# A change to a kernel

A Trainium2 kernel in raw Bass. Each change is traced through the code before it is run; then its result is given, and at the end why.

## The inputs

From the reference program:

~~~python
D_MODEL = 1024
BATCH = 1
SEQ = 512
DEPTH = 2
N_MIXERS = 2
EPS = 1e-6
POOL_WINDOWS = (2, 4, 8, 16)
N_POOL_GROUPS = len(POOL_WINDOWS)
POOL_GROUP_DIM = D_MODEL // N_POOL_GROUPS
HEAD_DIM = 64
N_HEADS = D_MODEL // HEAD_DIM
D_ATTN = N_HEADS * HEAD_DIM
ATTN_PATTERNS = ((128, 1), (512, 4), (2048, 16))
N_ATTN_GROUPS = len(ATTN_PATTERNS)
HEAD_GROUPS = tuple(N_HEADS // N_ATTN_GROUPS + (1 if g < N_HEADS % N_ATTN_GROUPS else 0) for g in range(N_ATTN_GROUPS))
ROPE_THETA = 10000.0
D_FF = -(-8 * D_MODEL // (3 * 256)) * 256
N_POOL_LAYERS = (DEPTH + 1) // 2
N_ATTN_LAYERS = DEPTH // 2
NEG_INF = -1e30
MIX_WIDTH = D_MODEL
SGU_CHUNK = 128
SGU_WIDTH = MIX_WIDTH // 2
SGU_GROUPS = 4
SGU_GROUP_DIM = SGU_WIDTH // SGU_GROUPS
ATT_WIDTH = MIX_WIDTH - SGU_WIDTH
ATT_HEAD_DIM = 64
ATT_HEADS = ATT_WIDTH // ATT_HEAD_DIM
IDX_HEADS = 4
IDX_HEAD_DIM = 64
TOPK_MAX = 256
ROPE_THETA_2 = 500000.0
ROPE_FRACTION = 4
D_FF_2 = 2816
Q_BLOCK = 128
RMS_EPS = 1e-6
def setup_inputs(seed=0):
    out = dict(first_inputs(seed))
    for name, value in second_inputs(seed + 1).items():
        if name != "x":
            out[name + "_2"] = value
    return out
def setup_inputs(seed=0):
    import zlib
    import numpy as np
    out = dict(_drawn_inputs(seed))
    spreads = {}
    factors = {'ada_b_2': 3.999,
     'norm_ffn1_2': 8.0,
     'norm_mix_2': 6.584,
     'sgu_b_2': 8.0,
     'norm_ffn2_2': 8.0,
     'final_norm_2': 2.73}
    for name, (base, spread) in spreads.items():
        noise = np.random.default_rng([zlib.crc32(name.encode()), seed]).standard_normal(out[name].shape)
        drawn = base * np.exp(spread * noise) if base else spread * noise
        out[name] = __import__('jax').numpy.asarray(drawn.astype(out[name].dtype))
    for name, factor in factors.items():
        out[name] = (out[name] * factor).astype(out[name].dtype)
    return out
~~~

## The kernel

This version passes the check below. Parts that the changes do not touch are left out, as marked.

~~~python
from contextlib import ExitStack
import numpy as np
import concourse.bass as bass
from concourse import mybir
P = 128
S = 512
D = 1024
KC = D // P
NB = S // P
DFF = 2816
NF = DFF // P
HD = 64
EPS = 1e-6
NEG = -1e30
TAKEN = -3e38
SLAB = 1024
RAW = 4
# ... lines 18 to 20 left out
FR = mybir.dt.float32r
# ... lines 22 to 24 left out
AX_X = mybir.AxisListType.X
# ... lines 26 to 29 left out
IDX_HEADS = 4
N_MOD = 9
OFF_U, OFF_VA, OFF_Q, OFF_K, OFF_V, OFF_IQ, OFF_IK, OFF_IW = 0, 512, 1024, 1536, 2048, 2560, 2816, 2880
VEC_ROWS = {}
# ... lines 34 to 36 left out
    VEC_ROWS[_name] = _at
    _at += _n
N_VEC = _at
# ... lines 40 to 42 left out
    ident = np.eye(P, dtype=np.float32)
# ... lines 44 to 53 left out
    squares = np.concatenate([ident, half_turn, part_turn, upper], 1)
# ... lines 55 to 63 left out
        bias = np.where(rule, 0.0, NEG).astype(np.float32)
# ... lines 65 to 68 left out
    small = np.zeros((P, 67), np.float32)
# ... lines 70 to 88 left out
def program(nc, x, norm_mix, norm_ffn, norm_final, pool_w_in, pool_w_group, pool_scale, pool_w_out,
# ... lines 90 to 92 left out
    with ExitStack() as ctx:
# ... lines 94 to 96 left out
        def place(name, shape, dt=F32, at=None):
            size = int(np.prod(shape[1:])) * 4
            if at is None:
                at = cursor[0]
                cursor[0] += (size + 31) // 32 * 32
                assert cursor[0] <= arena_at + 212480, (name, cursor[0] - arena_at)
            return nc.alloc_sbuf_tensor_at(name, shape, dt, offset=at)
        xT = place("xT", [P, KC, S])
        h_hi = place("h_hi", [P, KC, S], FR)
        h_lo = place("h_lo", [P, KC, S], FR)
# ... lines 107 to 111 left out
        ada_acc = place("ada_acc", [P, 512])
        sumsq = place("sumsq", [P, S])
        sq_at = cursor[0]
        sq = place("sq", [P, 2, S])
        diag_hi = place("diag_hi", [P, NB, P], FR, at=sq_at)
        diag_lo = place("diag_lo", [P, NB, P], FR, at=sq_at + S * 4)
        turn_hi = place("turn_hi", [P, 2, P], FR)
        ones_r = place("ones_r", [P, P], FR)
        sd4 = place("sd4", [P, 4, NB])
        work_at = cursor[0]
        work = place("work", [P, 4, S])
        vec = place("vec", [P, N_VEC])
        adab = place("adab", [P, 2 * N_MOD * KC])
        mod = place("mod", [P, 2 * N_MOD * KC])
        coefs = place("coefs", [P, 2, 5, KC])
        squares = place("squares", [P, 4, P])
        small = place("small", [P, 67])
        ones = place("ones", [P, 1])
        cact = place("cact", [P, KC])
        scratch1 = place("scratch1", [P, 1])
        reg = cursor[0]
# ... lines 133 to 138 stand in the diff
            at, got = reg, {}
            for name, shape, dt in items:
# ... lines 141 to 162 left out
        def head_layout(prefix, n, more):
# ... lines 164 to 166 left out
            got["fine"] = place(prefix + "fine", [P, 6, NB, 16], at=reg + 2 * n * S * 4)
            got["cTh"] = place(prefix + "cTh", [P, S], FR, at=reg + 3 * n * S * 4)
            got["cTl"] = place(prefix + "cTl", [P, S], FR, at=reg + (3 * n + 1) * S * 4)
            return got | side
# ... lines 171 to 176 stand in the diff
            ("iqTh", [P, 2, S], FR), ("iqTl", [P, 2, S], FR), ("ikTh", [P, 1, S], FR), ("ikTl", [P, 1, S], FR),
            ("uT", [P, 4, S], F32), ("vaN", [P, NB, 512], F32),
# ... lines 179 to 187 left out
        bank = [ctx.enter_context(nc.psum_tensor(f"bank{i}", [P, S], F32)) for i in range(8)]
        def sem(name):
            return ctx.enter_context(nc.semaphore(name))
# ... lines 191 to 197 left out
        s_used = sem("slab_used_by_pe")
        s_x = sem("x_chunk_ready")
        s_sq = sem("square_ready")
        s_sum = sem("square_added")
        s_mean = sem("mean_ready")
        s_sd = sem("deviation_ready")
        s_rstd = sem("rstd_diagonal_ready")
        s_spread = sem("rstd_on_all_partitions")
        s_htmp = sem("normed_chunk_ready")
        s_hhi = sem("h_hi_ready")
        s_hlo = sem("h_lo_ready")
        s_actT = sem("tile_out_by_act")
        s_dveT = sem("tile_out_by_dve")
        s_down = sem("down_chunk_done")
        s_ahi = sem("act_hi_ready")
# ... lines 213 to 218 stand in the diff
        s_act = sem("act_step_done")
        s_setup = sem("vectors_transposed")
        s_vec = sem("vectors_on_partitions")
        s_ones = sem("ones_ready")
# ... lines 223 to 231 left out
        s_postmm = sem("post_mm_done")
        s_post = sem("post_done")
# ... lines 234 to 248 left out
        s_exp = sem("exp_done")
        s_tr = sem("probs_transposed")
        s_pth = sem("probsT_hi_ready")
        s_pt = sem("probsT_ready")
# ... lines 253 to 261 left out
        s_on = sem("o_scaled")
        s_otr = sem("coef_spread")
# ... lines 264 to 269 stand in the diff
            return w.rearrange("(k p) c -> p k c", p=P)
        def pairs_of(w, col0, n_pairs):
# ... lines 272 to 280 left out
        for kind in ("q", "k", "v", "va", "u"):
# ... lines 282 to 292 left out
        down_of = [ffn_w_down[0], ffn_w_down[1], ffn1_w_out_2[0], ffn2_w_out_2[0], ffn1_w_out_2[1], ffn2_w_out_2[1]]
        for f, w in ((2, ffn1_w_in_2[0]), (3, ffn2_w_in_2[0]), (4, ffn1_w_in_2[1]), (5, ffn2_w_in_2[1])):
# ... lines 295 to 302 stand in the diff
        V0 = [0, 8, 12]
        ACT0 = {"pool": 0} | {f: 8 + NF * f for f in range(6)}
        ATT = [dict(nh=16, u0=0, h0=0, b=a1), dict(nh=8, u0=64, h0=16, b=a2), dict(nh=8, u0=96, h0=24, b=a2)]
# ... lines 306 to 318 left out
        PO0 = [0, 24, 24 + 19]
# ... lines 320 to 434 left out
        def _(act):
            steps = [0]
            def link(ins):
                steps[0] += 1
                ins.then_inc(s_act, 1)
                act.wait_ge(s_act, steps[0])
            def split_hi(nb, i=0):
                if nb >= n_slabs:
                    return
                act.wait_ge(s_load[nb % RAW], 16 * (nb // RAW + 1) + 16 * i)
                for m in (1, 2):
                    if nb == N0[f"proj{m}"] + 2:
                        act.wait_ge(s_ik2, 32 * m)
                if nb >= SPL:
                    act.wait_ge(s_used, nb - SPL + 1 + 4 * i)
                nc.scalar.activation(w_hi[:, nb % SPL, :], raw[:, nb % RAW, :], ACT.Copy).then_inc(s_hi, 1)
            def square_chunk(q, k):
                act.wait_ge(s_x, 8 * q + k + 1)
                n = 7 * q + k
                if k == 0:
                    if q:
                        act.wait_ge(s_sd, q)
                    nc.scalar.activation(sumsq[:], xT[:, 0, :], ACT.Square).then_inc(s_sq, 1)
                else:
# ... lines 459 to 464 stand in the diff
                nc.scalar.activation(sd4[:, 0, :], bank[7][:, 0:NB], ACT.Sqrt, bias=small[:, 65:66]).then_inc(s_sd, 1)
                if q in LATE:
                    split_hi(N0[LATE[q]] + 1)
                if hname is None:
                    return
                base = H0[hname]
                for k in range(KC):
                    act.wait_ge(s_htmp, HT0[hname] + k + 1)
                    if shift is None:
                        nc.scalar.activation(h_hi[:, k, :], work[:, k % 4, :], ACT.Copy).then_inc(s_hhi, 1)
                    else:
                        if k == 0:
                            act.wait_ge(s_mod, 18 if shift < 72 else 36)
                        nc.scalar.activation(h_hi[:, k, :], work[:, k % 4, :], ACT.Identity,
                                             bias=mod[:, shift + k:shift + k + 1]).then_inc(s_hhi, 1)
# ... lines 480 to 498 stand in the diff
                    if f in (2, 4) and s in (17, 19):
                        j = (s - 17) // 2
# ... lines 501 to 515 stand in the diff
                split_hi(nb + 5)
                for j in range(4):
# ... lines 518 to 520 left out
            def project(m, groups, bufs):
# ... lines 522 to 524 left out
                def relus(x0):
                    for x in (x0, x0 + 1):
# ... lines 527 to 530 left out
                        nc.scalar.activation(work[:, x % 2, 0:n], bank[6 + x % 2][:, 0:n], ACT.Relu).then_inc(s_relu, 1)
                turning = []
                for g, (slabs, tiles) in enumerate(groups + [(0, [])]):
                    if m and g == 3:
                        act.wait_ge(s_iw, m)
                        nc.scalar.activation(bufs["wi"][:].rearrange("p b h -> p (b h)"), bank[6][:, 0:16], ACT.Copy)\
                            .then_inc(s_wi, 1)
                    for j in range(slabs):
# ... lines 539 to 544 stand in the diff
                            aux = bank[4 + (staged - len(turning) + turning.index((kind, idx))) % 2]
                            act.wait_ge(s_postmm, PO0[m] + staged - len(turning) + turning.index((kind, idx)) + 1)
                            nc.scalar.activation(bufs["vNh"][:, :, idx * P:(idx + 1) * P], aux[:].rearrange("p (b d) -> p b d", d=P),
                                                 ACT.Copy).then_inc(s_vh, 1)
# ... lines 549 to 624 left out
            def attention(m):
# ... lines 626 to 641 left out
                for u in range(nu):
# ... lines 643 to 649 left out
                    if u >= 2:
                        act.wait_ge(s_tr, u0 + u - 1)
                    nc.scalar.activation(b_["P"][:, u % 2, 0:n], bank[SCORE_BANKS[u % 3]][:, 0:n], ACT.Exp, scale=-1.0,
                                         bias=b_["nmx"][:, u:u + 1], accum_out=b_["den"][:, u:u + 1]).then_inc(s_exp, 1)
# ... lines 654 to 659 left out
                nc.scalar.activation(a1["fine"][:, 1], a1["fine"][:, 0], ACT.Exp).then_inc(s_ae, 1)
                o_out(nh - 1)
                act.wait_ge(s_otr, OT0[m] + 1)
# ... lines 663 to 669 stand in the diff
                       ("f1", norm_ffn1_2), ("mix2", norm_mix_2), ("f2", norm_ffn2_2)]
            for name, v in vectors:
                n = v.shape[0] * KC
                r = VEC_ROWS[name]
                act.dma_start(vrows[r:r + n, :], v.rearrange("l (k p) -> (l k) p", p=P)).then_inc(s_vecs, 16)
            for name, v in (("norm_final", norm_final), ("final2", final_norm_2)):
                r = VEC_ROWS[name]
                act.dma_start(vrows[r:r + KC, :], v.rearrange("(k p) -> k p", p=P)).then_inc(s_vecs, 16)
# ... lines 678 to 693 left out
            for j in range(4):
                split_hi(nb + 2 * j + 2)
                split_hi(nb + 2 * j + 3)
                for c in (6 - 2 * j, 7 - 2 * j):
                    act.wait_ge(s_used, nb + 2 * j + 2)
                    nc.scalar.activation(uP[:, c, :], bank[2 * (j % 2) + c % 2][:], ACT.Copy).then_inc(s_actT, 1)
# ... lines 700 to 703 left out
            for j in range(2):
                split_hi(nb + j + 2)
                for c in range(4 - 4 * j, 8 - 4 * j):
                    act.wait_ge(s_used, nb + j + 1)
# ... lines 708 to 720 stand in the diff
            norm_tail(5, "n5", 0)
            for l in range(2):
# ... lines 723 to 734 left out
        def _(dve):
            steps = [0]
            V = nc.vector
            def link(ins):
                steps[0] += 1
                ins.then_inc(s_dve, 1)
                dve.wait_ge(s_dve, steps[0])
            def split_lo(nb, i=0):
                if nb >= n_slabs:
                    return
                dve.wait_ge(s_hi, nb + 1 + 4 * i)
                V.tensor_tensor(w_lo[:, nb % SPL, :], raw[:, nb % RAW, :], w_hi[:, nb % SPL, :].bitcast(F32),
                                ALU.subtract).then_inc(s_lo, 1)
            def add_square(q, k):
                if k == 0:
                    return
                dve.wait_ge(s_sq, 8 * q + k + 1)
# ... lines 752 to 758 stand in the diff
                link(V.reciprocal(inv, sd4[:, 0, :]))
                link(V.tensor_copy(hi.bitcast(FR), inv))
                V.tensor_tensor(lo, inv, hi, ALU.subtract)
# ... lines 762 to 767 stand in the diff
                rstd = bank[6]
                if hname is None:
                    dst = xT if q == 4 else yT
                    for k in range(KC):
                        V.scalar_tensor_tensor(out=dst[:, k, :], in0=xT[:, k, :], scalar=gains[:, k:k + 1], in1=rstd[:],
                                               op0=ALU.mult, op1=ALU.mult).then_inc(s_x, 1)
                    return
                base, ht = H0[hname], HT0[hname]
                for k in range(KC + 1):
                    if k < KC:
                        if k >= 4:
                            dve.wait_ge(s_hlo, base + k - 3)
                        V.scalar_tensor_tensor(out=work[:, k % 4, :], in0=xT[:, k, :], scalar=gains[:, k:k + 1],
                                               in1=rstd[:], op0=ALU.mult, op1=ALU.mult).then_inc(s_htmp, 1)
                    if k:
                        c = k - 1
                        dve.wait_ge(s_hhi, base + c + 1)
                        sh = 0.0 if shift is None else mod[:, shift + c:shift + c + 1]
                        V.scalar_tensor_tensor(out=h_lo[:, c, :], in0=work[:, c % 4, :], scalar=sh,
                                               in1=h_hi[:, c, :].bitcast(F32), op0=ALU.add, op1=ALU.subtract)\
                            .then_inc(s_hlo, 1)
            def residual(c, src, gate):
                V.scalar_tensor_tensor(out=xT[:, c, :], in0=src, scalar=1.0 if gate is None else gate[:, c:c + 1],
                                       in1=xT[:, c, :], op0=ALU.mult, op1=ALU.add).then_inc(s_x, 1)
            def ffn(f, q_next, gate):
                nb, at, dt, aa = N0[f"ffn{f}"], AT0[f"ffn{f}"], DT0[f"ffn{f}"], ACT0[f]
                def ada_half(i, half):
                    dve.wait_ge(s_adaload[half], 16 * (N_MOD * f + 1) + 16 * i)
                    for j in range(4):
                        k = 4 * half + j
                        if k:
                            dve.wait_ge(s_adastep, 8 * N_MOD * f + k + 8 * i)
                        w = ada_w[:, half, j, :]
                        if k == 0:
                            ins = V.tensor_scalar(ada_acc[:], w, cact[:, 0:1], None, ALU.mult)
                        else:
# ... lines 804 to 833 stand in the diff
                else:
                    with dve.Fori(0, NF // 2) as i:
                        body(i, False)
# ... lines 837 to 840 left out
                def down_done(half, c):
                    if c < 3:
                        dve.wait_ge(s_down, 6 * f + 3 * half + c + 1)
                    else:
                        dve.wait_ge(s_used, nb + 44 + 11 * (half + 1))
                for s in range(22):
# ... lines 847 to 850 left out
                    if 11 <= s < 15:
                        c = s - 11
                        down_done(0, c)
# ... lines 854 to 864 stand in the diff
                dve.wait_ge(s_mod, 18 * (l + 1))
                for n, (vecname, sc) in enumerate((("f1", 8), ("mix2", 32), ("f2", 56))):
                    r = VEC_ROWS[vecname] + 8 * l
# ... lines 868 to 871 left out
            def out_phase(name, q_next, gate):
                nb, dt = N0[name], DT0[name]
                for j in range(4):
                    split_lo(nb + 2 * j + 2)
                    if j < 3:
                        split_lo(nb + 2 * j + 3)
                    for c in (2 * j, 2 * j + 1):
# ... lines 879 to 885 stand in the diff
                r, ang, t, pos = (side["ang"][:, j, :] for j in range(4))
                if step == 0:
# ... lines 888 to 904 left out
                V.tensor_scalar(side["cos"][:, j, :], r, pi, -pi, ALU.min, ALU.max).then_inc(s_tab, 1)
                dve.wait_ge(s_tab, 2 * (m - 1) + j + 1)
            def project(m, groups, bufs):
# ... lines 908 to 911 left out
                def posts(tiles):
                    for kind, idx in tiles:
                        j = post[0]
                        post[0] += 1
                        aux = bank[4 + j % 2]
                        if m and kind == "v":
                            dve.wait_ge(s_vh, V0[m] + idx + 1)
                            v = slice(idx * P, (idx + 1) * P)
# ... lines 920 to 929 stand in the diff
                        rot = bufs["rot"][:, i % 2, :]
                        dve.wait_ge(s_postmm, PO0[m] + j + 1)
# ... lines 932 to 934 left out
                        V.tensor_tensor(rot, rot, bufs["turned"][:], ALU.add).then_inc(s_rot, 1)
                        dve.wait_ge(s_roth, RO0[m] + i + 1)
                        if kind == "ik":
                            V.tensor_tensor(bufs["ikTl"][HD:P, 0, :], rot[0:HD, :], bufs["ikTh"][0:HD, 0, :].bitcast(F32), ALU.subtract)
                            V.tensor_tensor(bufs["ikTl"][0:HD, 0, :], rot[0:HD, :], bufs["ikTh"][0:HD, 0, :].bitcast(F32),
                                            ALU.subtract).then_inc(s_post, 1)
# ... lines 941 to 962 left out
                def index_sums(x0):
                    for x in (x0, x0 + 1):
# ... lines 965 to 972 left out
                        V.scalar_tensor_tensor(out=w, in0=work[:, x % 2, 0:(b + 1) * P], scalar=bufs["wi"][:, b, h:h + 1],
                                               in1=bufs["causal"][:, TRI[b]:TRI[b + 1]] if h == 0 else w,
                                               op0=ALU.mult, op1=ALU.add).then_inc(s_idx, 1)
                for g, (slabs, tiles) in enumerate(groups):
                    for j in range(slabs):
                        slot = 2 * g + j
                        if m and 7 <= slot <= 12:
                            index_sums(2 * (slot - 7))
                        if not m or not POOL_LO[0] <= n + 2 + j - nb < POOL_LO[1]:
# ... lines 982 to 987 stand in the diff
                            for blocks, rounds in ROUNDS[slot]:
                                for _ in range(rounds):
# ... lines 990 to 995 left out
                    if m and g == 2:
                        dve.wait_ge(s_wtr, m)
                        V.tensor_tensor(bufs["wT"][:], bank[7][:].rearrange("p (g t) -> p g t", t=P),
                                        upper.unsqueeze(1).to_broadcast([P, 4, P]), ALU.mult).then_inc(s_wT, 1)
# ... lines 1000 to 1112 left out
            def attention(m):
# ... lines 1114 to 1139 left out
                            V.tensor_tensor(h_lo[:, cc, :].rearrange("p (b d) -> p b d", d=P), bufs["vN"][:, :, c * P:(c + 1) * P],
                                            h_hi[:, cc, :].bitcast(F32).rearrange("p (b d) -> p b d", d=P), ALU.subtract)\
# ... lines 1142 to 1175 left out
                V.tensor_tensor(bufs["cTl"][0:nh, :], bank[6][0:nh, :], bufs["cTh"][0:nh, :].bitcast(F32), ALU.subtract).then_inc(s_cl, 1)
                dve.wait_ge(s_o, t["h0"] + nh)
                c0, base = 4 if m else 0, H0[f"attn{m}"]
                for n in range(nh // 2 + 1):
                    if n < nh // 2:
                        dve.wait_ge(s_otr, OT0[m] + n + 2)
                        if n >= 2:
                            dve.wait_ge(s_hlo, base + c0 + n - 1)
                        V.tensor_tensor(work[:, n % 2, :], bufs["oT"][:, n, :], bank[7 - n % 2][:], ALU.mult).then_inc(s_on, 1)
# ... lines 1185 to 1192 stand in the diff
                dve.wait_ge(s_xtr, k + 1)
                V.tensor_copy(xT[:, k, :], bank[k % 4][:]).then_inc(s_x, 1)
                add_square(0, k - 1) if k else None
# ... lines 1196 to 1201 stand in the diff
            def gain(name, l=0):
                r = VEC_ROWS[name] + 8 * l
                return vec[:, r:r + 8]
            norm_tail(0, "n0", gain("norm_mix", 0))
            nb = N0["pool_in"]
            def window(j):
                g = 3 - j
                for n, c in enumerate((6 - 2 * j, 7 - 2 * j)):
                    t = 2 * j + n
                    dve.wait_ge(s_actT, t + 1)
# ... lines 1212 to 1214 left out
                    for step in range(g + 1):
                        sh, dst = 2 ** step, winA[:, step % 2, :]
# ... lines 1217 to 1234 left out
            for j in range(2):
                split_lo(nb + j + 2)
                for n, c in enumerate(range(4 - 4 * j, 8 - 4 * j)):
                    dve.wait_ge(s_ahi, 4 * j + n + 1)
                    r = VEC_ROWS["pool_scale"] + c
# ... lines 1240 to 1252 stand in the diff
                add_square(5, k)
            norm_tail(5, "n5", coefs[:, 0, 0, :], 0)
# ... lines 1255 to 1272 left out
        def _(pe):
            T = nc.tensor
# ... lines 1275 to 1281 left out
            def pair(nb, banks, mh, ml, ready=None, i=0):
                for half in range(2):
                    half_pair(nb, half, banks, mh, ml, ready, i)
            def half_pair(nb, half, banks, mh, ml, ready=None, i=0):
                hi, lo = slab(nb + half, 256)
                pe.wait_ge(s_lo, nb + half + 1 + 4 * i)
                order = [(c, j) for c in range(2) for j in range(4)]
                if ready is not None:
                    order = [(c, j) for j in range(4) for c in range(2)]
                for c, j in order:
                    k = 4 * half + j
                    if ready is not None and c == 0:
                        pe.wait_ge(ready[0], ready[1] + k + 1)
                    ins = mm3(bank[banks[c]][:], hi[:, j, c * P:(c + 1) * P], lo[:, j, c * P:(c + 1) * P],
                              mh[:, k, :], ml[:, k, :], k == 0, k == KC - 1)
                ins.then_inc(s_used, 1)
# ... lines 1298 to 1319 stand in the diff
                nb, at, dt, aa = N0[f"ffn{f}"], AT0[f"ffn{f}"], DT0[f"ffn{f}"], ACT0[f]
# ... lines 1321 to 1338 stand in the diff
                        body(i, True)
                    with pe.Fori(N_MOD, NF // 2) as i:
                        body(i, False)
# ... lines 1342 to 1344 left out
                def down(half, kk, i=0, loop=False, signal=False):
# ... lines 1346 to 1350 left out
                    for c in range(4):
                        for j in range(2):
# ... lines 1353 to 1357 left out
                            dst = bank[(4 if half == 0 else 0) + c][:].rearrange("p (o s) -> p o s", o=1)
# ... lines 1359 to 1370 left out
            def out_phase(name, mh, ml, ready, free):
                nb, dt = N0[name], DT0[name]
                for s, v in free:
                    pe.wait_ge(s, v)
                for j in range(4):
                    if j >= 2:
                        pe.wait_ge(s_x, free_x[name] + 2 * (j - 1))
                    first = OUT_BANK[name] + 2 * (j % 2)
                    pair(nb + 2 * j, (first, first + 1), mh, ml, ready if j == 0 else None)
            free_x = {"pool_out": 8, "out0": 24, "out1": 56, "out2": 80}
            def project(m, groups, bufs, hname):
# ... lines 1382 to 1415 left out
                for g, (slabs, tiles) in enumerate(groups):
# ... lines 1417 to 1421 left out
                    if g >= 2:
                        pe.wait_ge(s_actT, at + counts[g - 2])
# ... lines 1424 to 1430 stand in the diff
                                    pe.wait_ge(s_wi, m)
                                    pe.wait_ge(s_wT, m)
                                index_scores(between)
                    else:
# ... lines 1435 to 1439 left out
                        ins.then_inc(s_used, 1)
# ... lines 1441 to 1447 left out
                    if m and g == 2:
                        pe.wait_ge(s_iwT, m)
                        rows = slice(HD, HD + IDX_HEADS)
# ... lines 1451 to 1653 left out
            for j in range(2):
                if j:
                    pe.wait_ge(s_actT, 8)
                pe.wait_ge(s_lo, nb + j + 1)
                hi, lo = slab(nb + j, 256)
                for g in range(2):
                    for c in range(2):
                        t = 4 * (1 - j) + 2 * g + c
                        for k in range(2):
                            src = 4 * (1 - j) + 2 * g + k
                            w = 3 - src // 2
                            pe.wait_ge(s_plo, 2 * w + 2)
                            ins = mm3(bank[t][:], hi[:, 2 * g + k, c * P:(c + 1) * P], lo[:, 2 * g + k, c * P:(c + 1) * P],
# ... lines 1667 to 1679 stand in the diff
            for l in range(2):
                q = 5 + 3 * l
                ffn(2 + 2 * l, ["n5", "n8"][l])
# ... lines 1683 to 1720 left out
~~~

## The check

Each version is built for the chip and then run in the instruction-level simulator with its race detector on. The run must end, and the outputs must be finite and agree with the reference within bounds. A version can fail by a data race, a semaphore race, a deadlock, NaN or inf, wrong values, a read of memory that it has not written, or a refusal by the build. The simulator fills memory that was never written with NaN and refuses most reads of bytes that still belong to an earlier tile.

## Change 1, to the kernel above

~~~diff
--- before.py
+++ after.py
@@ -133,6 +133,10 @@
         REG_END = reg + 2 * NF * S * 4
         assert REG_END <= arena_at + 212480, REG_END - arena_at
         ident, upper = squares[:, 0, :], squares[:, 3, :]
+        quarter_sum = squares[:, 1, :]
+        ada_turned = place("ada_turned", [P, S // 32, 32], at=sq_at)
+        ada_cols = place("ada_cols", [P, S // 32])
+        rstd_all = sumsq
         act_hi = place("act_hi", [P, NF, S], FR, at=reg)
         act_lo = place("act_lo", [P, NF, S], FR, at=reg + NF * S * 4)
         def layout(prefix, items):
@@ -171,6 +175,8 @@
         a1 = head_layout("a1_", 8, [("vN", [P, NB, 8 * P], F32), ("masks", [P, 3, TRI[NB]], BF), ("nmx", [P, 64], F32),
                                     ("den", [P, 64], F32)])
         a1["PTl1"] = place("a1_probsT_lo1", [P, PT_BLOCKS * P], FR, at=reg + 32 * S * 4)
+        a1["out_hi"] = place("a1_out_hi", [P, KC, S], FR, at=reg + KC * S * 4)
+        a1["out_lo"] = place("a1_out_lo", [P, KC, S], FR, at=reg + 4 * KC * S * 4)
         SCORE_AT = reg + (16 + 4 + 6 + 4 + 4) * S * 4
         a2 = head_layout("a2_", 4, [
             ("vNh", [P, NB, 4 * P], FR),
@@ -213,6 +219,8 @@
         s_alo = sem("act_lo_ready")
         s_adaload = [sem(f"ada_half{h}_loaded") for h in range(2)]
         s_adastep = sem("ada_partial_sum")
+        s_adaturn = sem("ada_sum_turned")
+        s_adacols = sem("ada_sum_by_quarters")
         s_adamm = sem("ada_reduced")
         s_mod = sem("modulation_ready")
         s_dve = sem("dve_step_done")
@@ -264,6 +272,9 @@
         s_ytr = sem("y_transposed")
         s_ynat = sem("y_natural_ready")
         s_out = [sem(f"out_block{b}_stored") for b in range(NB)]
+        s_gate = sem("gate_scaled_by_rstd")
+        s_up = sem("up_scaled_by_rstd")
+        s_wide = sem("rstd_in_sbuf")
         s_even = sem("even_chunk_of_a_slab_done")
         s_part = sem("first_part_added_to_x")
         def kview(w):
@@ -295,8 +306,10 @@
             gate_of[f], up_of[f] = w[:, 0:DFF], w[:, DFF:2 * DFF]
         H0 = {name: 8 * i for i, name in enumerate(
             ["n0", "n1", "n2", "attn0", "n3", "n5", "n6", "attn1", "n7", "n8", "n9", "attn2", "n10"])}
-        HT0 = {name: 8 * i for i, name in enumerate(["n0", "n1", "n2", "n3", "n5", "n6", "n7", "n8", "n9", "n10"])}
-        LATE = {1: "ffn0", 2: "proj0", 3: "ffn1", 4: "ffn2", 6: "proj1", 7: "ffn3", 8: "ffn4", 9: "proj2", 10: "ffn5"}
+        HT0 = {name: 8 * i for i, name in enumerate(["n0", "n5", "n6", "n7", "n8", "n9", "n10"])}
+        SCALED_AFTER = {1: "n1", 2: "n2", 3: "n3"}
+        GAIN_ROW = {1: VEC_ROWS["norm_ffn"], 2: VEC_ROWS["norm_mix"] + KC, 3: VEC_ROWS["norm_ffn"] + KC}
+        LATE = {4: "ffn2", 6: "proj1", 7: "ffn3", 8: "ffn4", 9: "proj2", 10: "ffn5"}
         OT0 = [0, 9, 14]
         OUT_BANK = {"pool_out": 4, "out0": 0, "out1": 0, "out2": 0}
         SCORE_BANKS = (0, 1, 6)
@@ -459,6 +472,13 @@
                     if n - 1 >= 2:
                         act.wait_ge(s_sum, n - 2)
                     nc.scalar.activation(sq[:, (n - 1) % 2, :], xT[:, k, :], ACT.Square).then_inc(s_sq, 1)
+            def gained_hi(q, k):
+                act.wait_ge(s_x, 8 * q + k + 1)
+                r = GAIN_ROW[q] + k
+                nc.scalar.activation(h_hi[:, k, :], xT[:, k, :], ACT.Identity, scale=vec[:, r:r + 1]).then_inc(s_hhi, 1)
+            def deviation(q):
+                act.wait_ge(s_mean, q + 1)
+                nc.scalar.activation(sd4[:, 0, :], bank[7][:, 0:NB], ACT.Sqrt, bias=small[:, 65:66]).then_inc(s_sd, 1)
             def norm_tail(q, hname, shift):
                 nc.scalar.activation(scratch1[:], small[:, 65:66], ACT.Sqrt)
                 act.wait_ge(s_mean, q + 1)
@@ -480,19 +500,31 @@
             def residual_squares(q, ks):
                 for k in ks:
                     square_chunk(q, k)
+                    if q in SCALED_AFTER:
+                        gained_hi(q, k)
             def ffn(f, q_next):
                 nb, at, dt, aa = N0[f"ffn{f}"], AT0[f"ffn{f}"], DT0[f"ffn{f}"], ACT0[f]
-                with act.Fori(0, NF // 2) as i:
+                def body(i, first=False):
                     split_hi(nb + 2, i)
                     split_hi(nb + 3, i)
+                    if first:
+                        deviation(2 * f + 1)
                     for c in range(2):
-                        act.wait_ge(s_used, nb + 2 + 4 * i)
-                        nc.scalar.activation(work[:, c, :], bank[c][:], ACT.Silu).then_inc(s_actT, 1)
+                        if f < 2:
+                            act.wait_ge(s_gate, NF * f + c + 1 + 2 * i)
+                            nc.scalar.activation(work[:, c, :], work[:, c, :], ACT.Silu).then_inc(s_actT, 1)
+                        else:
+                            act.wait_ge(s_used, nb + 2 + 4 * i)
+                            nc.scalar.activation(work[:, c, :], bank[c][:], ACT.Silu).then_inc(s_actT, 1)
                     split_hi(nb + 4, i)
                     split_hi(nb + 5, i)
                     for c in range(2):
                         act.wait_ge(s_dveT, dt + c + 1 + 2 * i)
                         nc.scalar.activation(act_hi[:, bass.ds(i * 2 + c, 1), :], work[:, 2 + c:3 + c, :], ACT.Copy).then_inc(s_ahi, 1)
+                if f < 2:
+                    body(0, True)
+                with act.Fori(1 if f < 2 else 0, NF // 2) as i:
+                    body(i)
                 for s in range(22):
                     if s < 21:
                         split_hi(nb + 44 + s + 2)
@@ -501,15 +533,16 @@
                         act.wait_ge(s_tab, f - 2 + j + 1)
                         nc.scalar.activation(side["cos"][:, j, :], side["cos"][:, j, :], ACT.Sin).then_inc(s_sin, 1)
                     if 12 <= s < 16:
-                        square_chunk(q_next, s - 12)
-                for k in range(4, 8):
-                    square_chunk(q_next, k)
+                        residual_squares(q_next, (s - 12,))
+                residual_squares(q_next, (4, 5, 6))
+                if q_next in SCALED_AFTER:
+                    split_hi(nb + 67)
+                residual_squares(q_next, (7,))
             def out_phase(name, q_next):
                 nb = N0[name]
                 for j in range(4):
                     split_hi(nb + 2 * j + 2)
-                    if j < 3:
-                        split_hi(nb + 2 * j + 3)
+                    split_hi(nb + 2 * j + 3)
                     residual_squares(q_next, (2 * j, 2 * j + 1))
             def out_rest(name, q_next):
                 nb = N0[name]
@@ -539,6 +572,8 @@
                         if m and 7 <= 2 * g + j <= 12:
                             relus(2 * (2 * g + j - 7))
                         split_hi(n + 2 + j)
+                        if m == 0 and g == 0 and j == 0:
+                            deviation(2)
                     n += slabs
                     for kind, idx in turning:
                         if kind == "v":
@@ -663,7 +698,7 @@
                 nc.scalar.activation(b_["cTh"][0:nh, :], bank[6][0:nh, :], ACT.Copy).then_inc(s_ch, 1)
                 for n in range(nh // 2):
                     act.wait_ge(s_on, OT0[m] + n + 2)
-                    nc.scalar.activation(h_hi[:, n + (4 if m else 0), :], work[:, n % 2, :], ACT.Copy).then_inc(s_hhi, 1)
+                    nc.scalar.activation(a1["out_hi"][:, n, :], work[:, n % 2, :], ACT.Copy).then_inc(s_hhi, 1)
             act.dma_start(squares[:], squares_c.rearrange("p (n c) -> p n c", c=P)).then_inc(s_const, 16)
             act.dma_start(small[:], small_c).then_inc(s_const, 16)
             vectors = [("norm_mix", norm_mix), ("norm_ffn", norm_ffn), ("pool_scale", pool_scale), ("c", c_2),
@@ -708,13 +743,10 @@
                     r = VEC_ROWS["pool_scale"] + c
                     nc.scalar.activation(act_hi[:, c ^ 4, :], bank[c][:], ACT.Identity, scale=vec[:, r:r + 1]).then_inc(s_ahi, 1)
             out_phase("pool_out", 1)
-            norm_tail(1, "n1", None)
             ffn(0, 2)
-            norm_tail(2, "n2", None)
             project(0, A1_GROUPS, a1)
             attention(0)
             out_phase("out0", 3)
-            norm_tail(3, "n3", None)
             ffn(1, 4)
             norm_tail(4, None, None)
             residual_squares(5, range(8))
@@ -752,7 +784,7 @@
                 if k > 1:
                     dve.wait_ge(s_sum, 7 * q + k - 1)
                 V.tensor_tensor(sumsq[:], sumsq[:], sq[:, (7 * q + k - 1) % 2, :], ALU.add).then_inc(s_sum, 1)
-            def norm_tail(q, hname, gains, shift=None):
+            def rstd_diagonals(q):
                 inv, hi, lo = sd4[:, 1, :], sd4[:, 2, :], sd4[:, 3, :]
                 eye = ident.unsqueeze(1).to_broadcast([P, NB, P])
                 dve.wait_ge(s_sd, q + 1)
@@ -762,6 +794,13 @@
                 V.tensor_tensor(diag_hi[:], eye, hi.unsqueeze(2).to_broadcast([P, NB, P]), ALU.mult).then_inc(s_rstd, 1)
                 dve.wait_ge(s_rstd, 2 * q + 1)
                 V.tensor_tensor(diag_lo[:], eye, lo.unsqueeze(2).to_broadcast([P, NB, P]), ALU.mult).then_inc(s_rstd, 1)
+            def gained_lo(q, k):
+                r = GAIN_ROW[q] + k
+                dve.wait_ge(s_hhi, H0[SCALED_AFTER[q]] + k + 1)
+                V.scalar_tensor_tensor(out=h_lo[:, k, :], in0=xT[:, k, :], scalar=vec[:, r:r + 1],
+                                       in1=h_hi[:, k, :].bitcast(F32), op0=ALU.mult, op1=ALU.subtract).then_inc(s_hlo, 1)
+            def norm_tail(q, hname, gains, shift=None):
+                rstd_diagonals(q)
                 if q in LATE:
                     split_lo(N0[LATE[q]] + 1)
                 dve.wait_ge(s_spread, q + 1)
@@ -804,30 +843,58 @@
                             ins = V.scalar_tensor_tensor(out=ada_acc[:], in0=w, scalar=cact[:, k:k + 1], in1=ada_acc[:],
                                                          op0=ALU.mult, op1=ALU.add)
                         ins.then_inc(s_adastep, 1)
-                def body(i, ada):
+                def body(i, ada, first=False):
                     split_lo(nb + 2, i)
                     if ada:
                         ada_half(i, 0)
                     split_lo(nb + 3, i)
+                    if first:
+                        rstd_diagonals(2 * f + 1)
+                        dve.wait_ge(s_spread, 2 * f + 2)
+                        V.tensor_copy(rstd_all[:], bank[6][:]).then_inc(s_wide, 1)
+                        dve.wait_ge(s_wide, f + 1)
+                    if f < 2:
+                        for c in range(2):
+                            dve.wait_ge(s_used, nb + 2 + 4 * i)
+                            V.tensor_tensor(work[:, c, :], bank[c][:], rstd_all[:], ALU.mult).then_inc(s_gate, 1)
                     if ada:
                         ada_half(i, 1)
+                    if ada:
+                        dve.wait_ge(s_adastep, 8 * N_MOD * f + 8 + 8 * i)
+                        V.transpose(ada_turned[:].rearrange("p b r -> p (b r)"), ada_acc[:]).then_inc(s_adaturn, 1)
+                        dve.wait_ge(s_adaturn, N_MOD * f + 1 + i)
+                        V.tensor_reduce(ada_cols[:], ada_turned[:], AX_X, ALU.add).then_inc(s_adacols, 1)
                     split_lo(nb + 4, i)
                     split_lo(nb + 5, i)
                     dve.wait_ge(s_alo, aa + 2 * i)
+                    if f < 2:
+                        for c in range(2):
+                            dve.wait_ge(s_used, nb + 4 + 4 * i)
+                            V.tensor_tensor(work[:, 2 + c, :], bank[2 + c][:], rstd_all[:], ALU.mult).then_inc(s_up, 1)
                     for c in range(2):
-                        dve.wait_ge(s_used, nb + 4 + 4 * i)
                         dve.wait_ge(s_actT, at + c + 1 + 2 * i)
-                        V.tensor_tensor(work[:, 2 + c, :], work[:, c, :], bank[2 + c][:], ALU.mult).then_inc(s_dveT, 1)
+                        if f < 2:
+                            dve.wait_ge(s_up, NF * f + c + 1 + 2 * i)
+                            V.tensor_tensor(work[:, 2 + c, :], work[:, 2 + c, :], work[:, c, :], ALU.mult).then_inc(s_dveT, 1)
+                        else:
+                            dve.wait_ge(s_used, nb + 4 + 4 * i)
+                            V.tensor_tensor(work[:, 2 + c, :], work[:, c, :], bank[2 + c][:], ALU.mult).then_inc(s_dveT, 1)
                     for c in range(2):
                         dve.wait_ge(s_ahi, aa + c + 1 + 2 * i)
                         V.tensor_tensor(act_lo[:, bass.ds(i * 2 + c, 1), :], work[:, 2 + c:3 + c, :],
                                         act_hi[:, bass.ds(i * 2 + c, 1), :].bitcast(F32), ALU.subtract).then_inc(s_alo, 1)
                     if ada:
                         dve.wait_ge(s_adamm, N_MOD * f + 1 + i)
-                        V.tensor_tensor(mod[:, bass.ds(i * 4 + 4 * N_MOD * f, 4)], bank[6][:, 0:4],
-                                        adab[:, bass.ds(i * 4 + 4 * N_MOD * f, 4)], ALU.add).then_inc(s_mod, 1)
+                        for r in range(4):
+                            rows = slice(32 * r, 32 * r + 32)
+                            ins = V.tensor_tensor(mod[rows, bass.ds(i * 4 + 4 * N_MOD * f, 4)],
+                                                  bank[5][rows, 0:S // 32].rearrange("p (j r) -> p r j", r=4)[:, r, :],
+                                                  adab[rows, bass.ds(i * 4 + 4 * N_MOD * f, 4)], ALU.add)
+                        ins.then_inc(s_mod, 1)
                 if f < 4:
-                    with dve.Fori(0, N_MOD) as i:
+                    if f < 2:
+                        body(0, True, True)
+                    with dve.Fori(1 if f < 2 else 0, N_MOD) as i:
                         body(i, True)
                     with dve.Fori(N_MOD, NF // 2) as i:
                         body(i, False)
@@ -854,11 +921,18 @@
                         residual(c, bank[4 + c][:], gate)
                     if 12 <= s < 16:
                         add_square(q_next, s - 12)
+                        if q_next in SCALED_AFTER:
+                            gained_lo(q_next, s - 12)
                 for c in range(4, 8):
                     down_done(1, c - 4)
                     residual(c, bank[c - 4][:], gate)
                     if c > 4:
+                        if q_next in SCALED_AFTER:
+                            gained_lo(q_next, c - 1)
                         add_square(q_next, c - 1)
+                if q_next in SCALED_AFTER:
+                    split_lo(nb + 67)
+                    gained_lo(q_next, 7)
                 add_square(q_next, 7)
             def modulation_gains(l):
                 m = 72 * l
@@ -879,7 +953,10 @@
                         dve.wait_ge(s_used, nb + 2 * j + 2)
                         residual(c, bank[OUT_BANK[name] + c % 4][:], gate)
                         if c:
+                            gained_lo(q_next, c - 1)
                             add_square(q_next, c - 1)
+                split_lo(nb + 9)
+                gained_lo(q_next, 7)
                 add_square(q_next, 7)
             def rope_tables(m, step):
                 pi = float(np.float32(3.1415925))
@@ -920,10 +997,15 @@
                             V.tensor_tensor(bufs["vNl"][:, :, v], aux[:].rearrange("p (b d) -> p b d", d=P),
                                             bufs["vNh"][:, :, v].bitcast(F32), ALU.subtract).then_inc(s_post, 1)
                             continue
-                        if kind in ("v", "va"):
+                        if kind == "v":
                             dve.wait_ge(s_postmm, PO0[m] + j + 1)
-                            dst = bufs["vN" if kind == "v" else "vaN"][:, :, idx * P:(idx + 1) * P]
-                            V.tensor_copy(dst, aux[:].rearrange("p (b d) -> p b d", d=P)).then_inc(s_post, 1)
+                            V.tensor_tensor(bufs["vN"][:, :, idx * P:(idx + 1) * P], aux[:].rearrange("p (b d) -> p b d", d=P),
+                                            sd4[:, 1, :].unsqueeze(2).to_broadcast([P, NB, P]), ALU.mult).then_inc(s_post, 1)
+                            continue
+                        if kind == "va":
+                            dve.wait_ge(s_postmm, PO0[m] + j + 1)
+                            V.tensor_copy(bufs["vaN"][:, :, idx * P:(idx + 1) * P], aux[:].rearrange("p (b d) -> p b d", d=P))\
+                                .then_inc(s_post, 1)
                             continue
                         i = rotated[0]
                         rotated[0] += 1
@@ -982,6 +1064,13 @@
                             if m and n + 2 + j == nb + POOL_LO[1]:
                                 dve.wait_ge(s_lo, n + 2 + j)
                             split_lo(n + 2 + j)
+                        if m == 0 and slot == 0:
+                            rstd_diagonals(2)
+                        if m == 0 and slot == 1:
+                            dve.wait_ge(s_spread, 3)
+                            for table in range(2):
+                                ins = V.tensor_tensor(bufs["cos"][:, table, :], bufs["cos"][:, table, :], bank[6][:], ALU.mult)
+                            link(ins)
                         if m and slot == 12:
                             dve.wait_ge(s_idx, 12 * m)
                         if m and slot >= 12:
@@ -1185,8 +1274,8 @@
                     if n:
                         c = c0 + n - 1
                         dve.wait_ge(s_hhi, base + c + 1)
-                        V.tensor_tensor(h_lo[:, c, :], work[:, (n - 1) % 2, :], h_hi[:, c, :].bitcast(F32), ALU.subtract)\
-                            .then_inc(s_hlo, 1)
+                        V.tensor_tensor(a1["out_lo"][:, c, :], work[:, (n - 1) % 2, :], a1["out_hi"][:, c, :].bitcast(F32),
+                                        ALU.subtract).then_inc(s_hlo, 1)
             V.memset(ones[:], 1.0 / D).then_inc(s_ones, 1)
             V.memset(ones_r[:].bitcast(F32), 1.0).then_inc(s_ones, 1)
             for k in range(KC):
@@ -1196,6 +1285,10 @@
             add_square(0, 7)
             dve.wait_ge(s_const, 32)
             V.tensor_copy(turn_hi[:], squares[:, 1:3, :]).then_inc(s_ones, 1)
+            dve.wait_ge(s_ones, 3)
+            link(V.tensor_reduce(quarter_sum[:, 0:32], ident.rearrange("p (g c) -> p c g", c=32), AX_X, ALU.add))
+            link(V.tensor_copy(quarter_sum[:, 32:P].rearrange("p (n c) -> p n c", c=32),
+                               quarter_sum[:, 0:32].unsqueeze(1).to_broadcast([P, 3, 32])))
             split_lo(0)
             split_lo(1)
             dve.wait_ge(s_vec, 1)
@@ -1240,13 +1333,10 @@
                     V.scalar_tensor_tensor(out=act_lo[:, c ^ 4, :], in0=bank[c][:], scalar=vec[:, r:r + 1],
                                            in1=act_hi[:, c ^ 4, :].bitcast(F32), op0=ALU.mult, op1=ALU.subtract).then_inc(s_alo, 1)
             out_phase("pool_out", 1, None)
-            norm_tail(1, "n1", gain("norm_ffn", 0))
             ffn(0, 2, None)
-            norm_tail(2, "n2", gain("norm_mix", 1))
             project(0, A1_GROUPS, a1)
             attention(0)
             out_phase("out0", 3, None)
-            norm_tail(3, "n3", gain("norm_ffn", 1))
             ffn(1, 4, None)
             norm_tail(4, None, gain("norm_final"))
             for k in range(1, KC):
@@ -1298,22 +1388,26 @@
             def keep_warm(n):
                 for _ in range(n):
                     T.matmul(bank[4][:, 0:2 * P], ones_r[:], turn_hi[:].rearrange("p n c -> p (n c)"), start=True, stop=True)
+            def square_sums(q):
+                pe.wait_ge(s_sum, 7 * q + 7)
+                for b in range(NB):
+                    ins = T.matmul(bank[7][:, b:b + 1], sumsq[:, b * P:(b + 1) * P], ones[:, 0:1], start=True, stop=True)
+                ins.then_inc(s_mean, 1)
+            def spread(q):
+                for n, d in enumerate((diag_hi, diag_lo)):
+                    pe.wait_ge(s_rstd, 2 * q + n + 1)
+                    ins = T.matmul(bank[6][:], ones_r[:], d[:].rearrange("p b t -> p (b t)"), start=n == 0, stop=n == 1)
+                ins.then_inc(s_spread, 1)
             def mean(q):
                 if q == 0:
                     pe.wait_ge(s_ones, 3)
                 else:
-                    pe.wait_ge(s_x, 8 * q + (5 if q == 1 else 4))
+                    pe.wait_ge(s_x, 8 * q + 4)
                     keep_warm(9)
-                pe.wait_ge(s_sum, 7 * q + 7)
-                for b in range(NB):
-                    ins = T.matmul(bank[7][:, b:b + 1], sumsq[:, b * P:(b + 1) * P], ones[:, 0:1], start=True, stop=True)
-                ins.then_inc(s_mean, 1)
+                square_sums(q)
                 if q:
                     keep_warm(6)
-                for n, d in enumerate((diag_hi, diag_lo)):
-                    pe.wait_ge(s_rstd, 2 * q + n + 1)
-                    ins = T.matmul(bank[6][:], ones_r[:], d[:].rearrange("p b t -> p (b t)"), start=n == 0, stop=n == 1)
-                ins.then_inc(s_spread, 1)
+                spread(q)
                 if q and q < 11:
                     keep_warm(48 if q == 4 else 10)
             def ffn(f, hname):
@@ -1321,18 +1415,24 @@
                 def body(i, ada, first=False):
                     if not first:
                         pe.wait_ge(s_actT, at + 2 * i)
+                    q = 2 * f + 1
+                    if first and f < 2:
+                        pe.wait_ge(s_x, 8 * q + 6)
                     pair(nb, (0, 1), h_hi, h_lo, (s_hlo, H0[hname]) if first else None, i)
                     if not first:
                         pe.wait_ge(s_dveT, dt + 2 * i)
-                    pair(nb + 2, (2, 3), h_hi, h_lo, None, i)
+                    if first and f < 2:
+                        square_sums(q)
+                        half_pair(nb + 2, 0, (2, 3), h_hi, h_lo, None, i)
+                        spread(q)
+                        half_pair(nb + 2, 1, (2, 3), h_hi, h_lo, None, i)
+                    else:
+                        pair(nb + 2, (2, 3), h_hi, h_lo, None, i)
                     if ada:
-                        pe.wait_ge(s_adastep, 8 * N_MOD * f + 8 + 8 * i)
+                        pe.wait_ge(s_adacols, N_MOD * f + 1 + i)
                         if not (f == 0 and first):
                             pe.wait_ge(s_mod, N_MOD * f + i)
-                        for j in range(4):
-                            ins = T.matmul(bank[6][:, j:j + 1], ada_acc[:, j * P:(j + 1) * P], small[:, 66:67],
-                                           start=True, stop=True)
-                        ins.then_inc(s_adamm, 1)
+                        T.matmul(bank[5][:, 0:S // 32], quarter_sum[:], ada_cols[:], start=True, stop=True).then_inc(s_adamm, 1)
                 body(0, f < 4, True)
                 if f < 4:
                     with pe.Fori(1, N_MOD) as i:
@@ -1424,7 +1524,11 @@
                         pe.wait_ge(s_dveT2, RO0[m] + turned[g - 2])
                     if slabs == 2:
                         for half in range(2):
+                            if m == 0 and g < 2 and half == 0:
+                                pe.wait_ge(s_x, 8 * 2 + 6 + 2 * g)
                             half_pair(n, half, (2 * (g % 2), 2 * (g % 2) + 1), h_hi, h_lo, (s_hlo, H0[hname]) if g == 0 else None)
+                            if m == 0 and g == 0:
+                                square_sums(2) if half == 0 else spread(2)
                             if between is not None and half == 0:
                                 if between == 0:
                                     pe.wait_ge(s_post, PO0[m] + 3)
@@ -1667,13 +1771,10 @@
                                       p_hi[:, src, :], p_lo[:, src, :], k == 0, k == 1)
                 ins.then_inc(s_used, 1)
             out_phase("pool_out", act_hi, act_lo, (s_alo, 0), [(s_alo, 4)])
-            mean(1)
             ffn(0, "n1")
-            mean(2)
             project(0, A1_GROUPS, a1, "n2")
             attention(0)
-            out_phase("out0", h_hi, h_lo, (s_hlo, H0["attn0"]), [(s_pt, ATT[1]["u0"]), (s_exp, ATT[1]["u0"])])
-            mean(3)
+            out_phase("out0", a1["out_hi"], a1["out_lo"], (s_hlo, H0["attn0"]), [(s_pt, ATT[1]["u0"]), (s_exp, ATT[1]["u0"])])
             ffn(1, "n3")
             mean(4)
             mean(5)
~~~

### Trace

1. The diff, hunk by hunk.
 - Layout: `quarter_sum` on `squares[:, 1, :]`; `ada_turned` at `sq_at`; `ada_cols` placed with no `at`; `rstd_all = sumsq`; `a1["out_hi"]` at `reg` + 8 units and `a1["out_lo"]` at `reg` + 32 units (a unit is S*4 = 2048 bytes).
 - Semaphores: s_adaturn, s_adacols, s_gate, s_up, s_wide are new. HT0 and LATE lose n1, n2, n3.
 - ACT: `gained_hi`, `deviation`, a peeled first FFN body for f < 2, two moved `split_hi`, and attention output into `a1["out_hi"][:, n, :]`.
 - DVE: `rstd_diagonals`, `gained_lo`, gate and up scaled by `rstd_all`, ada sum by transpose and reduce, `mod` written from bank 5 in four quadrants, v and rope tables scaled, attention remainder into `a1["out_lo"][:, c, :]`, `quarter_sum` built.
 - PE: `mean` split into `square_sums` and `spread`; ada matmul into bank 5; out0 reads `a1["out_hi"]` and `a1["out_lo"]`.

2. Arithmetic of the ada sum. Blockwise 32x32 transpose: `ada_turned[32g+c, b, r]` = `ada_acc[32g+r, 32b+c]`, and the reduce sums over r. `quarter_sum[p, m]` is 1 where p%32 == m%32, so bank 5 holds at (m, b) the full sum of column 32b + m%32. For mod column j, partition 32r+c, the wanted column is 128j+32r+c, block 4j+r. The rearrange `"p (j r) -> p r j"` with `[:, r, :]` picks that block. The value is right if the buffers survive.

3. `quarter_sum` overwrites a square that `turn_hi` was copied from. `dve.wait_ge(s_ones, 3)` follows memset, memset and that copy, so the copy is complete. The two builders are linked, and PE reads only after s_adacols. Closed.

4. `ada_turned` covers 2048 bytes at `sq_at`, under diag_hi. PE reads diag_hi in `spread`; the DVE has passed `dve.wait_ge(s_spread, 2 * f + 2)` before the transpose. Later `sq` writes follow s_x of `q_next`, after the ada loops. Closed.

5. `rstd_all` is sumsq. PE reads sumsq in `square_sums`, before `spread`; the copy waits s_spread. ACT's next write of sumsq waits for s_x of the next residual, which follows all `s_up` waits on the DVE. Closed.

6. FFN semaphores, f = 0. Gate: DVE writes `work[:, c]` after `s_used`, s_gate reaches 1, 2; ACT waits `NF*f + c + 1 + 2*i`: 1, 2 at i = 0; 11, 12 at i = 5; 21, 22 at i = 10. For f = 1 the base is 22. s_up counts alike. PE reuses banks 0, 1 after s_actT, which follows s_gate, and banks 2, 3 after s_dveT, which follows s_up. Closed.

7. Start of ffn0: could the peeled body deadlock? PE runs the pair on banks 0, 1, then `square_sums(1)` waits s_sum 14, met by `add_square(1, 7)`. ACT passes two `split_hi`, then `deviation` waits s_mean 2. DVE waits s_sd 2, makes the diagonals, and waits s_spread 2 while PE runs a half pair and `spread(1)`. Slab nb+1 is now split in `out_phase` as nb_out+9 on both engines. No cycle appears.

8. Where does `ada_cols` live? `place` with `at is None` takes `at = cursor[0]`. The line immediately before the hunk is `reg = cursor[0]`, and the hunk's first context lines, `REG_END = ...` and its assert, do not advance cursor. `ada_turned` passes `at=sq_at`, so it does not advance cursor either. Hence `ada_cols` starts at byte `reg`, 16 floats or 64 bytes per partition. Next comes `act_hi = place("act_hi", [P, NF, S], FR, at=reg)`. So `ada_cols` is `act_hi[:, 0, 0:16]`.

9. Does something order the two uses? ffn0, i = 0:
 - DVE: `V.tensor_reduce(ada_cols[:], ...)` raises s_adacols to 1, then goes on to the products and s_dveT.
 - PE: after the second pair and `pe.wait_ge(s_adacols, 1)`, `T.matmul(bank[5][:, 0:S // 32], quarter_sum[:], ada_cols[:], ...)` reads the 64 bytes and raises s_adamm.
 - ACT: `act.wait_ge(s_dveT, dt + 1)`, then `nc.scalar.activation(act_hi[:, bass.ds(i * 2 + c, 1), :], ...)` with c = 0 writes `act_hi[:, 0, :]`, those bytes among them.

10. The DVE's chain to s_dveT holds `s_used` nb+4, raised by PE's half pair before the ada matmul, and s_actT from ACT. It holds no wait on s_adamm: `dve.wait_ge(s_adamm, N_MOD * f + 1 + i)` comes after act_lo, after s_ahi. ACT itself never waits on s_adamm in the body. So PE's read of `ada_cols` and ACT's write of `act_hi[:, 0, :]` are unordered. The Trainium skill's overview calls unsynchronised concurrent access to one memory a real hazard, engines being independent.

11. Even with lucky timing, i = 1 makes the reduce write its sums over `act_hi[:, 0, 0:16]`, which the down projection needs later. The values of tokens 0 to 15 would then be spoiled in ffn0 through ffn3.

12. Bank 5: its DVE read at i = 8 precedes s_dveT of i = 9, on which PE's trip 10 waits, so down's bank 5 write is ordered. Four quadrant writes of `mod` precede one increment on the last; the Trainium skill's PSUM page gives VectorE a strict FIFO queue. Closed.

13. Attention output. For m = 0, out_lo (units 32 to 39) and out_hi (8 to 15) are written after `s_o` covers all heads, and PE out0 reads them. For m = 1, ACT formerly wrote `h_hi[:, n + 4, :]`; now it writes `a1["out_hi"][:, n, :]` for n = 0..3, while DVE has c0 = 4 and reads `a1["out_hi"][:, 4..7]`, bytes ACT did not write here. The calls for out1 and out2 on PE are left out and untouched by the diff. The indices disagree in any case, so layers 1 and 2 would also be wrong.

14. project(0): v takes `sd4[:, 1, :]` per token, and the tables take bank 6 after s_spread 3. The wait for the load of the tables is in left-out lines, so that point stays open.

15. Weighing. Step 9's missing order is met first, in the first trip of ffn0, and exists on every schedule since no semaphore chain joins the two accesses. The overwrite of step 11 and the index mismatch of step 13 come later and would give wrong values. With the race detector on, the forecast is a data race between PE's read of `ada_cols` and ACT's write of `act_hi` chunk 0.

Verdict before the run: it fails with a data race (chance of passing: 3 in 100).

### Result

The version failed with a data race.

~~~text
RaceCondition: Single-core race (core 0)
WRITE(act_hi_76) without proper synchronization with prior op READ(ada_cols_75) which is PE instruction #576, but this WRITE is only synchronized with PE instructions through #575.
Prior Instruction I-8873 :  PE Matmult wait:S[ada_sum_by_quarters]>=1 out=[dt.float32@bank5_set:[[512, 128], [1, 16]]] in=[dt.float32@ada_cols_75_set:[[16, 128], [1, 16]], dt.float32@squares_69_set+128:[[512, 128], [1, 128]]] start_tensor_calc=True stop_tensor_calc=True tile_size=(128, 128) tile_position=(0, 0)  update:S[ada_reduced]++1
Current Instruction I-1302 : ACT Activation wait:S[tile_out_by_dve]>=1 out=[dt.float32r@act_hi_76_set:[[11264, 128], [1, 512]]] in=[dt.float32@work_64_set+1024:[[2048, 128], [1, 512]], 0, 1, 0] func=ActivationFunctionType.Copy  update:S[act_hi_ready]++1
~~~

## Trying a fix

Steps 8 to 10 found it: PE #576, the `ada_cols_75` read, races ACT's `act_hi_76` write, synchronized only through PE #575. `ada_cols` needs bytes outside `act_hi`; the `diag_lo` half needs no new space. Step 13's index mismatch needs `h_hi`, `h_lo` back for nonzero `m`.

~~~diff
--- before.py
+++ after.py
@@ -136,5 +136,5 @@
         quarter_sum = squares[:, 1, :]
         ada_turned = place("ada_turned", [P, S // 32, 32], at=sq_at)
-        ada_cols = place("ada_cols", [P, S // 32])
+        ada_cols = place("ada_cols", [P, S // 32], at=sq_at + S * 4)
         rstd_all = sumsq
         act_hi = place("act_hi", [P, NF, S], FR, at=reg)
@@ -699,5 +699,6 @@
                 for n in range(nh // 2):
                     act.wait_ge(s_on, OT0[m] + n + 2)
-                    nc.scalar.activation(a1["out_hi"][:, n, :], work[:, n % 2, :], ACT.Copy).then_inc(s_hhi, 1)
+                    out_hi = h_hi[:, n + 4, :] if m else a1["out_hi"][:, n, :]
+                    nc.scalar.activation(out_hi, work[:, n % 2, :], ACT.Copy).then_inc(s_hhi, 1)
             act.dma_start(squares[:], squares_c.rearrange("p (n c) -> p n c", c=P)).then_inc(s_const, 16)
             act.dma_start(small[:], small_c).then_inc(s_const, 16)
@@ -1275,5 +1276,6 @@
                         c = c0 + n - 1
                         dve.wait_ge(s_hhi, base + c + 1)
-                        V.tensor_tensor(a1["out_lo"][:, c, :], work[:, (n - 1) % 2, :], a1["out_hi"][:, c, :].bitcast(F32),
+                        out_hi, out_lo = (h_hi, h_lo) if m else (a1["out_hi"], a1["out_lo"])
+                        V.tensor_tensor(out_lo[:, c, :], work[:, (n - 1) % 2, :], out_hi[:, c, :].bitcast(F32),
                                         ALU.subtract).then_inc(s_hlo, 1)
             V.memset(ones[:], 1.0 / D).then_inc(s_ones, 1)
~~~

`ada_cols` now sits beside `ada_turned` in the square buffer. The DVE passes `s_spread` before the first reduce and `s_adamm` before the next one, and ACT's later squares follow `s_x`, so PE's read is ordered. Layers 1 and 2 regain matching chunks. No space total grows. The main risk is in left-out lines: the load wait of the rope tables and what `out_hi` and `out_lo` overlay. These leave moderate doubt. Chance of passing: 73 in 100.

The patched version passed the check.

The run confirms that placing `ada_cols` at `sq_at + S * 4` cures the race; the patched version was not run on a chip. It adds no order and gives up no part of the change. The two hunks for nonzero `m` guess at left-out lines, and no run tested them alone. "Step 13's index mismatch needs `h_hi`, `h_lo` back" and "Layers 1 and 2 regain matching chunks" are likely false: the changed lines probably run for m = 0 alone, so those layers needed no mending.

## Why change 1 failed

The deciding rule comes from the allocation by cursor in the code and from the simulator's race detector: a write must be ordered after an earlier read of the same bytes.

Before the change PE reduced `ada_acc` directly. That buffer lies below `reg`, outside `act_hi`, and the DVE refills it only after its wait on `s_adamm`, so ACT's write of `act_hi` needed no order against the sum.

A chip would be harmed too (not run): from trip 1 the DVE's `tensor_reduce` writes over chunk 0 of `act_hi` before the down projection reads it, in program order.

The trace in hindsight. The forecast of the trace was right, and steps 8 to 10 decided it. Step 13 is likely false in "so layers 1 and 2 would also be wrong", and step 15 repeats it as "the index mismatch". The claim assumed that m = 1 reaches those lines; the lines before them are left out, and the neighbouring `a1["fine"]`, fixed to the first layout, suggests that they run for m = 0 alone (likely). Step 14's open point about the load of the tables is settled for the simulator by the pass of the patched version. Step 11's spoiled values were not seen, since the race ended the failing run first.

To carry over. When a change adds a buffer through a cursor allocator, compare its place in the code with the line that freezes the base of an overlaid arena, here `reg = cursor[0]`; a buffer placed after it shares its bytes with whatever is put at that base.
